# A change to a kernel

A Trainium2 kernel in raw Bass. Each change is traced through the code before it is run; then its result is given, and at the end why.

## The inputs

From the reference program:

~~~python
D_MODEL = 1024
BATCH = 1
SEQ = 512
DEPTH = 2
DEC_BATCH = 8
DEC_SEQ = 8
PAST_LEN = 2048
PAGE_SIZE = 128
N_MIXERS = 2
N_MLA_LAYERS = (DEPTH + N_MIXERS - 1) // N_MIXERS
N_SSM_LAYERS = DEPTH // N_MIXERS
N_HEADS = 16
D_NOPE = 64
D_ROPE = 32
D_V = 64
Q_LORA = 512
KV_LORA = 256
ROPE_THETA = 10000.0
Q_BLOCK = 128
D_IN_MLA = Q_LORA + KV_LORA + D_ROPE
GROUP_SIZE = 16
N_GROUPS = D_MODEL // GROUP_SIZE
STATE_DIM = 64
DT_MIN = 1e-3
DT_MAX = 1e-1
D_FF = 4 * D_MODEL
EPS = 1e-6
kernel_name = "hybrid_mla_s5_decoder_step"
~~~

The reference program's inputs, by name, type and shape:

~~~text
x_prompt: float32 [1, 512, 1024]
x_sample: float32 [8, 8, 1024]
cache_ckv: float32 [1, 160, 128, 256]
cache_kpe: float32 [1, 160, 128, 32]
state_ssm_re: float32 [1, 8, 64, 64]
state_ssm_im: float32 [1, 8, 64, 64]
page_table: int32 [8, 16]
norm_mix: float32 [2, 1024]
norm_mlp: float32 [2, 1024]
norm_final: float32 [1024]
mla_w_in: float32 [1, 1024, 800]
mla_q_norm: float32 [1, 512]
mla_kv_norm: float32 [1, 256]
mla_w_q_up: float32 [1, 512, 1536]
mla_w_kv_up: float32 [1, 256, 2048]
mla_w_o: float32 [1, 1024, 1024]
ssm_a_re: float32 [1, 64, 64]
ssm_a_im: float32 [1, 64, 64]
ssm_log_dt: float32 [1, 64]
ssm_b_re: float32 [1, 64, 64, 16]
ssm_b_im: float32 [1, 64, 64, 16]
ssm_c_re: float32 [1, 64, 16, 64]
ssm_c_im: float32 [1, 64, 16, 64]
ssm_d: float32 [1, 1024]
ssm_w_glu: float32 [1, 1024, 2048]
mlp_w1: float32 [2, 1024, 4096]
mlp_w2: float32 [2, 4096, 1024]
~~~

## The kernel

This version passes the check below. Parts that the changes do not touch are left out, as marked.

~~~python
from contextlib import ExitStack
import math
import concourse.bass as bass
from concourse import mybir
from concourse.alu_op_type import AluOpType as ALU
F32 = mybir.dt.float32
F32R = mybir.dt.float32r
BF16 = mybir.dt.bfloat16
I32 = mybir.dt.int32
ACT = mybir.ActivationFunctionType
AX = mybir.AxisListType
ds = bass.ds
P = 128
D = 1024
KT = D // P
SEQ, DEC_B, DEC_Q = 512, 8, 8
NS = DEC_B * DEC_Q
N = SEQ + NS
HALF = N // 2
# ... lines 20 to 24 left out
BLK = SEQ // P
PAGES, PAGE = 16, 128
PAST = PAGES * PAGE
FF = 4 * D
EPS = 1e-6
# ... lines 30 to 39 left out
CUT = 2
HI, LO = 0, 1
PASSES = ((HI, (HI, LO)), (LO, (HI,)))
V_MIX, V_MLP, V_FIN, V_Q, V_KV, V_D = 0, 16, 32, 40, 44, 46
VROWS = 54
LOW_SPLIT = 4
AHEAD = 2
CREDIT = 1
class Tally:
    def __init__(self, sem):
        self.sem, self.n, self.i, self.stride, self.k = sem, 0, None, 0, 0
    def add(self, k=1):
# ... lines 52 to 65 left out
def build(nc, I, O):
    ctx = ExitStack()
    with ctx:
        def sb(name, shape, dt=F32):
            return ctx.enter_context(nc.sbuf_tensor(name, shape, dt))
        def sem(name):
            return ctx.enter_context(nc.semaphore(name))
# ... lines 73 to 76 left out
        arena, zR = sb_with_parts("arena", [P, 18432], [P, FF // P // 2, 2, N], F32R)
        side, hR = sb_with_parts("side", [P, 2 * KT * N], [P, KT, 2, N], F32R)
        xT = sb("xT", [P, KT, N])
        hT = sb("hT", [P, KT, N])
# ... lines 81 to 84 left out
        ones = sb("ones", [P, P])
# ... lines 86 to 91 left out
        vecs = sb("vecs", [P, VROWS])
        sq = sb("sq", [P, 2, N])
        kpR = sb("kpR", [P, N])
        acc = sb("acc", [P, N])
        rstd = sb("rstd", [P, N])
        tmpa = sb("tmpa", [P, 2, N])
        a8 = sb("a8", [P, 3, GP])
        stat = sb("stat", [P, 36])
# ... lines 100 to 110 left out
        CN = view(2048).rearrange("p (b n) -> p b n", b=DEC_B)
# ... lines 112 to 132 left out
        pages = side[:, 0:8192].rearrange("p (a g n) -> p a g n", a=2, g=PAGES)
        kpeN = sq[:, 0, 0:NS]
        kpeNat = sq[:, 1, 0:(BLK + 1) * ROPE].rearrange("p (t n) -> p t n", n=ROPE)
# ... lines 136 to 141 stand in the diff
        PW = view(20 * GP).rearrange("p (a q) -> p a q", a=20)
        Bn = view(2 * GP * GS).rearrange("p (a q i) -> p a q i", a=2, q=GP)
# ... lines 144 to 170 left out
        bank01 = ctx.enter_context(nc.psum_tensor("bank01", [P, 2, 512], F32))
        bank23 = ctx.enter_context(nc.psum_tensor("bank23", [P, 2, 512], F32))
        bank45 = ctx.enter_context(nc.psum_tensor("bank45", [P, 2, 512], F32))
        bank6 = ctx.enter_context(nc.psum_tensor("bank6", [P, 512], F32))
        bank7 = ctx.enter_context(nc.psum_tensor("bank7", [P, 512], F32))
        pair = [bank01, bank23]
# ... lines 177 to 196 left out
        h_hi, h_lo = sem("h_hi"), sem("h_lo")
        h_lo_v = sem("h_lo_v")
        z_hi, z_lo = sem("z_hi"), sem("z_lo")
        tile_done = sem("tile_done")
        tile_free = sem("tile_free")
        sq_ready = sem("sq_ready")
        sq_used = sem("sq_used")
        ss_done = sem("ss_done")
        var_ready = sem("var_ready")
        rstd_ready = sem("rstd_ready")
        h_ready = sem("h_ready")
# ... lines 208 to 233 left out
        wkvf_in, os_done, os_sb = sem("wkvf_in"), sem("os_done"), sem("os_sb")
# ... lines 235 to 244 left out
        yc_done, yc_sb, yb_done, yb_sb, g_sb = (sem("yc_done"), sem("yc_sb"), sem("yb_done"),
                                                sem("yb_sb"), sem("g_sb"))
# ... lines 247 to 252 stand in the diff
        B_GLU = B_MLP[0] + 64
        B_END = B_MLP[1] + 64
        T_X, T_A = 0, 8
        T_B = T_A + 7
        T_MLP = [T_B + 8, T_B + 8 + 48 + 16]
        T_GLU = T_MLP[0] + 48
# ... lines 259 to 265 stand in the diff
                return 16 * (n // RAW + 1) + (extra if n >= 6 else 0)
            return n * (16 // RAW) + (16 - (16 // RAW) * raw + extra)
        def halves(t):
            return t.rearrange("p (a n) -> p a n", a=2)
        def row(t, m):
            if isinstance(m, int):
                return t[:, m, :]
            return t[:, ds(m, 1), :].rearrange("p o n -> p (o n)")
# ... lines 274 to 284 left out
        def col(w, k0, m):
            return w[:, k0:k0 + 8, m * P:(m + 1) * P] if isinstance(m, int) else w[:, k0:k0 + 8, ds(m * P, P)]
# ... lines 287 to 293 stand in the diff
                                  min_val=0, max_val=I["cache_ckv"].shape[1] - 1)
        UNITS = [(h, blk) for h in range(2) for blk in range(BLK)]
# ... lines 296 to 299 left out
        def _(sp):
            def load_block(n, src, slot=None):
                slot = n % RAW if slot is None else slot
# ... lines 303 to 327 left out
            sp.dma_start(xnat[:, 0:BLK, :], I["x_prompt"][0].rearrange("(t p) n -> p t n", p=P)).then_inc(x_in, 16)
            sp.dma_start(xnat[0:NS, BLK, :], I["x_sample"].rearrange("b q n -> (b q) n")).then_inc(x_in, 16)
# ... lines 330 to 399 left out
            def load_mlp(i):
                for half in range(2):
                    n0 = B_MLP[i] + 32 * half
# ... lines 403 to 415 left out
            sp.wait_ge(blk_done, B_GLU)
# ... lines 417 to 422 left out
            for part in range(2):
                sp.wait_ge(hd_out[part], 16 * 4)
                gs = slice(part * GP, (part + 1) * GP)
                rows = slice(part * D // 2, (part + 1) * D // 2)
                for r in range(T):
                    sp.dma_start(U[GS * r:GS * r + GS, gs, :],
                                 HDR[rows, T - 1 - r, :].rearrange("(g i) c -> i g c", i=GS)).then_inc(u_in[part], 16)
            sp.wait_ge(xs_done, 11)
            sp.dma_start(BC[:, :, :, :], CSD[:, :, :, :]).then_inc(cs_in, 16)
            with sp.Fori(1, 4) as it:
                for s in range(4):
# ... lines 434 to 439 stand in the diff
            pool.sem_inc(z_lo, CREDIT)
            pool.memset(ones[:, :], 1.0).then_inc(ones_set, 1)
            pool.wait_ge(pw_sb, 1)
            pool.wait_ge(c_sb, 1)
            with pool.Fori(0, GP // QC // 2) as i:
                for par in range(2):
# ... lines 446 to 458 left out
                    pool.wait_ge(pstep, c * 2 + 2)
# ... lines 460 to 471 stand in the diff
                pool.tensor_copy(wq[:, :, :, 96:112], wq[:, :, :, 80:96]).then_inc(hw_swap, 1)
# ... lines 473 to 497 left out
            pool.dma_start(O["sample_kpe"].rearrange("a b q n -> (a b q) n"), kpeNat[0:NS, BLK, :]).then_inc(out_sem, 16)
            pool.dma_start(O["prompt_kpe"][0, 0].rearrange("(t p) n -> p t n", p=P), kpeNat[:, 0:BLK, :])\
                .then_inc(out_sem, 16)
            pool.dma_start(O["prompt_ckv"][0, 0].rearrange("(a t p) n -> p a t n", a=2, p=P)[:, 0],
                           ckvNat[:, 0, :, :]).then_inc(out_sem, 16)
            pool.dma_start(O["prompt_ckv"][0, 0].rearrange("(a t p) n -> p a t n", a=2, p=P)[:, 1],
# ... lines 504 to 510 stand in the diff
                    with pool.Fori(0, 8) as it:
                        for s in range(2):
                            pool.wait_ge(z_hi, it * 2 + (z0 + s + 1))
                            apart(pool)
# ... lines 515 to 521 stand in the diff
            pool.wait_ge(mi_zero, 1)
            for r in range(T):
# ... lines 524 to 526 left out
            for k in range(KT):
                pool.wait_ge(h_ready, H_MIX1 + k + 1)
                pool.dma_start(HDR[k * P:(k + 1) * P].rearrange("p s c -> p (s c)"), hT[:, k, :]).then_inc(hd_out[k // 4], 16)
            pool.wait_ge(f_sb, 2)
            for a, part in enumerate(("re", "im")):
                pool.dma_start(O[f"sample_ssm_{part}"][0].rearrange("b g p -> (b g p)")
                               .rearrange("(t m n) -> m t n", m=P, n=P),
# ... lines 534 to 547 stand in the diff
        def _(pe):
            for s in (t_done, pv_done, sc_done, dt_done, ov_done, olt_done, uk_done):
                pe.sem_inc(s, CREDIT)
            pe.sem_inc(kd_done, AHEAD)
            def transpose(out, in_, rows=None):
                k = in_.shape[0]
                b = in_.base_partition()
                return pe.transpose(out, in_, ident[b:b + k, b:b + k])
            pe.wait_ge(const_in, 16 * 11)
            pe.wait_ge(ones_set, 1)
            transpose(bank6[:, 0:VROWS], vrow[0:VROWS, :]).then_inc(vec_done, 1)
            pe.wait_ge(x_in, 32)
            for k in range(KT):
                if k >= 2:
                    pe.wait_ge(tile_free, k - 1)
                for j in range(BLK):
                    transpose(pair[k % 2][:, 0, j * P:(j + 1) * P], xnat[:, j, k * P:(k + 1) * P])
                transpose(pair[k % 2][:, 1, 0:NS], xnat[0:NS, BLK, k * P:(k + 1) * P]).then_inc(tile_done, 1)
            pe.wait_ge(tile_free, 8)
# ... lines 567 to 577 left out
            with pe.Fori(0, GP // QC // 2) as i:
                for par in range(2):
# ... lines 580 to 591 left out
                    for half in range(2):
                        for q in range(QC):
                            for a in range(2):
                                rows = slice(64 * half, 64 * half + 64)
# ... lines 596 to 600 left out
            def sum_squares(n, q_end):
                pe.wait_ge(sq_used, q_end)
                for a in range(2):
                    ins = pe.matmul(bank45[:, a, 0:HALF], ones[:, :], acc[:, a * HALF:(a + 1) * HALF],
                                    start=True, stop=True)
                ins.then_inc(ss_done, 1)
            def block_mm(n, bank, tokens, first, last, s=None, new=None):
                s = n % CUT if s is None else s
                pe.wait_ge(w_hi, n + 1)
                pe.wait_ge(w_lo, n + 1)
                steps = [(k, wp, xp) for k in range(8) for wp, parts in PASSES for xp in parts]
                if new is not None:
                    steps = [(k, wp, HI) for k in range(8) for wp in (HI, LO)] + [(k, HI, LO) for k in range(8)]
                for j, (k, wp, xp) in enumerate(steps):
                    if new is not None and wp == HI and xp == HI:
                        pe.wait_ge(h_hi, new + k + 1)
                    if new is not None and xp == LO:
                        pe.wait_ge(*low_part(new, k))
                    for a in range(2):
                        ins = pe.matmul(bank[:, a, 0:HALF], wR[:, s, wp, k, :],
                                        tokens(k, xp)[:, a * HALF:(a + 1) * HALF],
# ... lines 622 to 627 stand in the diff
                    sum_squares(1, Q_CKV)
                pe.wait_ge(tile_free, T_A + m - 1)
                block_mm(B_A + m, pair[(T_A + m) % 2], from_h, True, True, new=R_A if m == 0 else None)
            pe.wait_ge(var_ready, 2)
            sum_squares(2, Q_MLP0)
            pe.wait_ge(tile_free, T_B)
            pe.wait_ge(h_ready, H_CQ + 4)
# ... lines 635 to 658 left out
            with pe.Fori(0, PAIRS) as p:
# ... lines 660 to 667 left out
                pe.wait_ge(h_ready, H_CKV + 2)
# ... lines 669 to 718 left out
            def group_scores(b, par, g):
# ... lines 720 to 725 left out
                new = b * DEC_Q
# ... lines 727 to 752 left out
            def values(b, par):
# ... lines 754 to 772 left out
                new = CN[0:DEC_Q, b, :] if isinstance(b, int) else CN[0:DEC_Q, ds(b, 1), :].rearrange("p o n -> p (o n)")
                pe.matmul(bank23[:, 0, 0:256], PTN[0:DEC_Q, :], new, start=False, stop=True).then_inc(ov_done, 1)
# ... lines 775 to 780 left out
            pe.wait_ge(h_ready, H_CKV + 2)
            pe.wait_ge(kpe_raw, 1)
            for j in range(BLK):
# ... lines 784 to 787 left out
                transpose(pair[j % 2][:, 0, 256:256 + ROPE], kpR[64:96, j * P:(j + 1) * P]).then_inc(nat_done, 1)
            pe.wait_ge(nat_sb, 4)
            transpose(pair[0][0:NS, 0, 0:ROPE], kpR[64:96, SEQ:N]).then_inc(nat_done, 1)
            for j in range(4):
                for b in (2 * j, 2 * j + 1):
                    for r in range(2):
                        dst = [bank45[:, 0, :], bank45[:, 1, :], bank6[:, :], bank7[:, :]][j]
# ... lines 795 to 809 left out
            for h in range(HEADS):
                for r in range(2):
                    ins = pe.matmul(bank01[64 * (h % 2):64 * (h % 2) + 64, 0, (h // 2) * NS:(h // 2 + 1) * NS],
                                    wkvf[:, r, h * P + NOPE:(h + 1) * P],
                                    OLT[:, r, :, :].rearrange("p b (q h) -> p b q h", h=HEADS)[:, :, :, h],
                                    start=(r == 0), stop=(r == 1))
# ... lines 816 to 822 stand in the diff
                    with pe.Fori(0, 4) as it:
                        for s in range(4):
# ... lines 825 to 841 stand in the diff
            pe.wait_ge(tile_free, T_GLU)
            for a in range(2):
                for t in range(2):
                    ins = transpose(bank6[:, (2 * a + t) * P:(2 * a + t + 1) * P], h0n[:, 2 * a + t, :])
# ... lines 846 to 865 left out
            def chunk_outputs(k):
# ... lines 867 to 869 left out
                for q4 in range(4):
                    for half in range(2):
                        q = 4 * k + q4
                        rows = slice(64 * half, 64 * half + 64)
# ... lines 874 to 894 left out
            for k in range(KT):
                if k + 1 < KT:
                    chunk_outputs(k + 1)
                outputs_by_channel(k)
            pe.wait_ge(yc_sb, KT)
            with pe.Fori(0, 4) as it:
                for s in range(4):
                    if s % 2 == 0:
# ... lines 903 to 922 stand in the diff
                act.sem_inc(s, AHEAD)
            for s in (sig_ready, o_sb, p_exp, sc_sb, dt_sb):
                act.sem_inc(s, CREDIT)
            def copy(out, in_, scale=1.0):
                return act.activation(out, in_, ACT.Copy, scale=scale)
# ... lines 928 to 933 stand in the diff
            act.activation(nat[0:GP, 25, :], nat[0:GP, 23, :], ACT.Exp)
            act.activation(nat[0:GP, 26, :], nat[0:GP, 24, :], ACT.Sin)
            act.activation(nat[0:GP, 27, :], nat[0:GP, 24, :], ACT.Sin, scale=0.5).then_inc(aprep, 1)
            act.wait_ge(const_in, 16 * 11)
            copy(ident16[:, :], ident[:, :]).then_inc(mask_cut, 1)
            copy(cmask16[:, :], cmask[:, :]).then_inc(mask_cut, 1)
            act.wait_ge(vec_done, 1)
            copy(vecs[:, :], bank6[:, 0:VROWS]).then_inc(vec_sb, 1)
            for k in range(KT):
                act.wait_ge(tile_done, k + 1)
                copy(xT[:, k, 0:SEQ], pair[k % 2][:, 0, :])
                copy(xT[:, k, SEQ:N], pair[k % 2][:, 1, 0:NS]).then_inc(tile_free, 1)
                act.wait_ge(tile_free, k + 1)
                if k >= 2:
                    act.wait_ge(sq_used, k - 1)
                act.activation(sq[:, k % 2, :], xT[:, k, :], ACT.Square).then_inc(sq_ready, 1)
# ... lines 950 to 959 left out
            copy(PW[:, 16:20, :].rearrange("p a q -> p (a q)"), bank01[:, 1, 0:4 * GP]).then_inc(pw_sb, 1)
            with act.Fori(0, GP // QC // 2) as i:
                for par in range(2):
# ... lines 963 to 966 left out
                    copy(bstcs[par].rearrange("p a q n -> p a (q n)"), y_banks[par][:, :, :]).then_inc(yt_sb, 1)
                    act.wait_ge(kd_done, c + (1 + AHEAD))
                    for half in range(2):
                        ins = copy(kdc[0:GS, :, half, :],
                                   kd_banks[par][half][0:GS, :].rearrange("p (q n) -> p q n", q=QC))
                    ins.then_inc(kd_sb, 1)
            def cut_block(n, raw=None, place=None):
                raw = n % RAW if raw is None else raw
                place = n % CUT if place is None else place
                q = n // RAW if isinstance(n, int) else None
                act.wait_ge(w_loaded[raw], loads(n, raw))
# ... lines 978 to 991 stand in the diff
                act.wait_ge(blk_done, B_A + m + 1)
                act.wait_ge(sq_used, n - 1)
                src = pair[(T_A + m) % 2][:, :, 0:HALF]
                act.activation(halves(sq[:, n % 2, :]), src, ACT.Square).then_inc(sq_ready, 1)
                copy(halves(cqT[:, m, :] if m < 4 else ckvT[:, m - 4, :]), src).then_inc(tile_free, 1)
            root(1)
            root(2)
            def unit_exp(p, u):
# ... lines 1000 to 1002 left out
                act.activation(probs[u % 3][:, 0:n], score_banks[u % 3][:, 0:n], ACT.Exp,
                               bias=stat[:, u % 3:u % 3 + 1],
                               accum_out=stat[:, 3 + u % 3:4 + u % 3]).then_inc(p_exp, 1)
# ... lines 1006 to 1011 left out
            def head_out(p, h):
                act.wait_ge(pv_done, p * 8 + (4 * h + 4) + CREDIT)
                copy(hT[64 * h:64 * h + 64, ds(p, 1), 0:SEQ].rearrange("p o n -> p (o n)"),
                     bank45[64 * h:64 * h + 64, 0, :]).then_inc(o_sb, 1)
            with act.Fori(0, PAIRS) as p:
                for h in range(2):
                    act.wait_ge(q_done, p * 2 + (h + 1))
                    copy(halves(qT[0:NOPE, h, :]), pair[h][0:NOPE, :, 0:HALF], SCALE).then_inc(qn_sb, 1)
                act.wait_ge(k_done, p + 1)
                copy(kT[0:NOPE, 0, :], bank45[0:NOPE, 0, :]).then_inc(k_sb, 1)
                copy(kT[0:NOPE, 1, :], bank45[NOPE:P, 0, :]).then_inc(k_sb, 1)
                act.wait_ge(uk_done, p + 1 + CREDIT)
                copy(ukT[0:NOPE, :, :].rearrange("p a n -> p (a n)"), bank6[0:NOPE, :]).then_inc(uk_sb, 1)
# ... lines 1025 to 1046 left out
            def scores(b, par):
                for g in range(9):
# ... lines 1049 to 1056 left out
                    copy(S[:, par, g * 256:g * 256 + n], bank45[:, g % 2, 0:n]).then_inc(sc_sb, 1)
            def softmax(b, par):
                act.wait_ge(dm_ready, b + 1)
                act.activation(S[:, par, :], S[:, par, :], ACT.Exp, bias=stat[:, 24 + par:25 + par],
                               accum_out=stat[:, 26 + par:27 + par]).then_inc(d_exp, 1)
            def values(b, par):
                act.wait_ge(ov_done, b + CREDIT)
                for j in range(5):
                    act.wait_ge(dt_done, b * 5 + (j + 1) + CREDIT)
                    bank = [bank6, bank7][j % 2]
                    if j < 4:
                        copy(PT[:, 4 * j:4 * j + 4, :].rearrange("p g n -> p (g n)"), bank[:, :]).then_inc(dt_sb, 1)
                    else:
                        copy(PTN[0:DEC_Q, :], bank[0:DEC_Q, 0:P]).then_inc(dt_sb, 1)
# ... lines 1071 to 1085 left out
            copy(hT[:, :, SEQ:N], bank01[:, 0, :].rearrange("p (k n) -> p k n", k=KT)).then_inc(os_sb, 1)
            def mlp(i):
                for half in range(2):
                    n0, t0, z0 = B_MLP[i] + 32 * half, T_MLP[i] + 24 * half, 32 * i + 16 * half
                    act.wait_ge(tile_free, t0)
                    with act.Fori(0, 4) as it:
                        for s in range(4):
                            n = it * 4 + (n0 + s)
                            cut_block(n + 1, (n0 + s + 1) % RAW, (n0 + s + 1) % CUT)
                            act.wait_ge(blk_done, n + 1)
                            act.wait_ge(z_ready, it * 4 + max(z0 + s - 1, 0) + CREDIT)
                            act.activation(halves(tmpa[:, s % 2, :]), pair[(t0 + s) % 2][:, :, 0:HALF], ACT.Relu)\
                                .then_inc(tile_free, 1)
                            act.wait_ge(z_ready, it * 4 + (z0 + s + 1 + CREDIT))
# ... lines 1100 to 1105 stand in the diff
                                n = it * 4 + (n0 + 2 * j + c)
                                if isinstance(n, int) and n + 1 == B_END:
                                    continue
# ... lines 1109 to 1132 stand in the diff
                src = bank01[:, j % 2, 0:n * 2 * NC].rearrange("p (q a c) -> p q a c", q=n, a=2)
                copy(Z[:, 1:PC, :, 3 * j:3 * j + n].rearrange("p c a q -> p q a c"), src[:, :, :, 0:PC - 1])
                copy(XF[:, :, :, 3 * j:3 * j + n].rearrange("p c a q -> p q a c"), src[:, :, :, PC - 1:NC])\
# ... lines 1136 to 1146 left out
            copy(tmpa[:, 1, 0:512], bank7[:, :]).then_inc(f_sb, 1)
            copy(sq[0:GP, 0, 0:2 * P], bank6[0:GP, 0:2 * P]).then_inc(f_sb, 1)
            for k in range(KT):
                if k + 1 < KT:
                    chunk_outputs(k + 1)
# ... lines 1152 to 1158 stand in the diff
                act.wait_ge(blk_done, B_GLU + 2 * m + 1)
                if m >= 2:
                    act.wait_ge(x_new, m - 1)
                act.activation(halves(tmpa[:, m % 2, :]), pair[T_GLU % 2][:, :, 0:HALF], ACT.Sigmoid)\
# ... lines 1163 to 1179 stand in the diff
                dve.sem_inc(s, CREDIT)
            step = Tally(dstep)
            def own(ins):
                step.add()
                return ins.then_inc(dstep, 1)
            def settle():
                dve.wait_ge(dstep, step.now())
            tt = dve.tensor_tensor
            def clear_acc():
                own(dve.memset(acc[:, :], 0.0))
                settle()
            def add_square(n, place):
                dve.wait_ge(sq_ready, n + 1)
                dve.wait_ge(sq_used, n)
                tt(acc[:, :], acc[:, :], sq[:, place, :], ALU.add).then_inc(sq_used, 1)
            def norm(n, width, tiles, src, dst, v, by_token=False):
                dve.wait_ge(ss_done, n + 1)
# ... lines 1197 to 1203 stand in the diff
                        out = out.rearrange("p (s c) -> p s c", s=T)
                        x = x.rearrange("p (c s) -> p s c", s=T)
# ... lines 1206 to 1215 stand in the diff
                dve.wait_ge(w_hi, n + 1)
                tt(wR[:, place, LO, :, :], wraw[:, raw, :, :], wR[:, place, HI, :, :].bitcast(F32), ALU.subtract)\
# ... lines 1218 to 1305 left out
            with dve.Fori(0, GP // QC // 2) as i:
                step.enter(i, 28)
                for par in range(2):
# ... lines 1309 to 1331 left out
                    tt(flat(CA[:, 0]), tm[:, 0, :], tm[:, 1, :], ALU.subtract).then_inc(ca_ready, 1)
# ... lines 1333 to 1339 stand in the diff
                cut_rest(m + 1)
                add_square(Q_CQ + m, m % 2)
            dve.wait_ge(ss_done, 2)
            own(dve.memset(acc[:, :], 0.0))
# ... lines 1344 to 1348 left out
            dve.wait_ge(blk_done, B_B)
            bank = pair[(T_A + 6) % 2]
            own(tt(halves(tmpa[64:96, 0, :]), bank[64:96, :, 0:HALF], halves(ropek[64:96, :]), ALU.mult))
            tt(halves(tmpa[64:96, 1, :]), bank[96:128, :, 0:HALF], halves(ropek[96:128, :]), ALU.mult)\
                .then_inc(tile_free, 1)
            settle()
            dve.wait_ge(tile_free, T_B)
# ... lines 1356 to 1359 left out
            dve.tensor_copy(kpeN[0:ROPE, :], kpR[64:96, SEQ:N]).then_inc(kpe_raw, 1)
# ... lines 1361 to 1375 left out
            with dve.Fori(0, PAIRS) as p:
                step.enter(p, 4 + 8)
                for h in range(2):
# ... lines 1379 to 1382 left out
                    tt(qT[64:96, h, :], tmpa[64:96, 0, :], tmpa[64:96, 1, :], ALU.add).then_inc(qr_sb, 1)
# ... lines 1384 to 1417 left out
            def values(b, par):
                dve.wait_ge(d_exp, b + 1)
                dve.reciprocal(stat[:, 28 + par:29 + par], stat[:, 26 + par:27 + par]).then_inc(rl_ready, 1)
# ... lines 1421 to 1430 left out
            with dve.Fori(0, DEC_B // 2 - 1) as i:
# ... lines 1432 to 1437 left out
            values(DEC_B - 1, 1)
# ... lines 1439 to 1444 stand in the diff
                    with dve.Fori(0, 4) as it:
                        for s in range(4):
                            n = it * 4 + (n0 + s)
                            cut_rest(n + 1, (n0 + s + 1) % RAW, (n0 + s + 1) % CUT)
                            dve.wait_ge(tile_free, it * 4 + (t0 + s + 1))
                            dve.wait_ge(z_lo, it * 4 + max(z0 + s - 1, 0) + CREDIT)
# ... lines 1451 to 1457 stand in the diff
                            for c in range(2):
                                n = it * 4 + (n0 + 2 * j + c)
                                if isinstance(n, int) and n + 1 == B_END:
# ... lines 1461 to 1467 stand in the diff
                    with dve.Fori(0, 4 - final) as it:
                        down(it)
# ... lines 1470 to 1483 stand in the diff
                own(dve.tensor_copy(E[:, a, 0, :], a8[:, 2 * a, :]))
# ... lines 1485 to 1498 left out
            dve.tensor_copy(Z[:, PC:NC, :, :].rearrange("p b a q -> p a b q"),
                            bank6[:, :].rearrange("p (a b q) -> p a b q", a=2, b=DEC_B)).then_inc(h0_sb, 1)
# ... lines 1501 to 1562 left out
            own(tt(XG[:, 1], XG[:, 1], w[:, 1], ALU.add))
            settle()
            dve.tensor_copy(rstd[:, 0:1], a8[:, 0, 0:1]).then_inc(f_ready, 1)
            for part in range(2):
                dve.wait_ge(hd_out[part], 16 * 4)
            for k in range(KT):
                dve.wait_ge(yb_done, k + 1)
                dve.scalar_tensor_tensor(out=halves(hT[:, k, :]), in0=halves(hT[:, k, :]),
# ... lines 1571 to 1577 stand in the diff
                cut_rest(B_GLU + 2 * m + 2)
                dve.wait_ge(sig_ready, m + 1 + CREDIT)
                dve.wait_ge(blk_done, B_GLU + 2 * m + 2)
                tt(halves(g), halves(g), pair[(T_GLU + 1) % 2][:, :, 0:HALF], ALU.mult).then_inc(tile_free, 2)
# ... lines 1582 to 1592 stand in the diff
        "ssm_c_im", "ssm_d", "ssm_w_glu", "mlp_w1", "mlp_w2"]
_OUTS = [("y_prompt", (1, SEQ, D)), ("y_sample", (DEC_B, DEC_Q, D)),
         ("prompt_ckv", (1, 1, SEQ, KV_D)), ("prompt_kpe", (1, 1, SEQ, ROPE)),
# ... lines 1596 to 1600 left out
    half = ROPE // 2
# ... lines 1602 to 1619 left out
    arrays, ins, outs = {}, {}, {}
# ... lines 1621 to 1623 left out
        ins[name] = nc.dram_tensor(f"in_{name}", a.shape, mybir.dt.from_np(a.dtype), kind="ExternalInput").ap()
# ... lines 1625 to 1629 left out
~~~

## The check

Each version is built for the chip and then run in the instruction-level simulator with its race detector on. The run must end, and the outputs must be finite and agree with the reference within bounds. A version can fail by a data race, a semaphore race, a deadlock, NaN or inf, wrong values, a read of memory that it has not written, or a refusal by the build. The simulator fills memory that was never written with NaN and refuses most reads of bytes that still belong to an earlier tile. The race detector takes semaphore waits and drains, with what follows from them, as order. Queue order serves between TensorE's matmuls and transposes, except in the row-tile case below; on another engine it does not order a compute instruction's write after an earlier compute instruction's read, whatever the distance. It also counts as data races, when nothing orders them, two engines on one PSUM bank and 32-partition quadrant, reads included; two matmuls from different row tiles of one tiling mode into one bank and quadrant; and two Pool instructions in which different Q7 cores both read or both write the same 16 partitions, the cores being counted from each operand's start partition. A wait on an engine's compute instruction covers its earlier compute instructions. Most reads of SBUF or PSUM bytes last written under another tensor's name are refused, padding included.

## Change 1, to the kernel above

~~~diff
--- before.py
+++ after.py
@@ -136,6 +136,9 @@
         ckvNat = tmpa[:, :, 0:512].rearrange("p a (t n) -> p a t n", t=2)
         wkvf = side[:, 0:PAGES * 256].rearrange("p (r n) -> p r n", r=2)
         hid = sq
+        scaled = kpR[:, :]
+        ynat = side[:, 0:(BLK + 1) * D].rearrange("p (t n) -> p t n", n=D)
+        gained = hT[:, 0:2, :]
         offset[0] = 0
         xnat = view((BLK + 1) * D).rearrange("p (t n) -> p t n", n=D)
         nat = view(30 * P).rearrange("p (a n) -> p a n", a=30)
@@ -247,6 +250,8 @@
         f_ready, f_done, f_sb = sem("f_ready"), sem("f_done"), sem("f_sb")
         out_sem, aprep = sem("out_sem"), sem("aprep")
         y_out = sem("y_out")
+        fin_x, fin_t, fin_sb, fin_y, fin_ya = (sem("fin_x"), sem("fin_t"), sem("fin_sb"), sem("fin_y"), sem("fin_ya"))
+        part_add = sem("part_add")
         B_A = 0
         B_B = B_A + 7
         B_MLP = [B_B + 8, B_B + 8 + 64 + 16]
@@ -259,7 +264,7 @@
         T_OUT = T_MLP[1] + 48
         R_A, R_B, R_MLP, R_GLU, R_END = 0, 8, [16, 32], 24, 40
         Q_MIX0, Q_CQ, Q_CKV, Q_MLP0, Q_MIX1, Q_MLP1, Q_FIN, Q_END = 0, 8, 12, 14, 22, 30, 38, 46
-        H_MIX0, H_CQ, H_CKV, H_MLP0, H_MIX1, H_MLP1, H_FIN = 0, 8, 12, 14, 22, 30, 38
+        H_MIX0, H_CQ, H_CKV, H_MIX1 = 0, 8, 12, 14
         def loads(n, raw):
             extra = 32 if raw == 6 % RAW else 0
             if isinstance(n, int):
@@ -287,7 +292,10 @@
         def apart(eng):
             eng.sem_inc(waited, 1)
         def low_part(n0, k):
-            return (h_lo, n0 // 2 + k + 1) if k < LOW_SPLIT else (h_lo_v, n0 // 2 + k - LOW_SPLIT + 1)
+            by_pool, by_vector = {R_A: (0, 0), R_B: (4, 4), R_MLP[0]: (None, 8), R_GLU: (8, 16), R_MLP[1]: (None, 20)}[n0]
+            if by_pool is None:
+                return h_lo_v, by_vector + k + 1
+            return (h_lo, by_pool + k + 1) if k < LOW_SPLIT else (h_lo_v, by_vector + k - LOW_SPLIT + 1)
         def physical(eng, i, par, g):
             at = i * (2 * PAGES) + (par * PAGES + g)
             return eng.value_load(ptab[0:1, at:at + 1] if isinstance(at, int) else ptab[0:1, ds(at, 1)],
@@ -434,6 +442,14 @@
                     load_block(it * 4 + (B_GLU + s), w_glu[:, :, ds(it * (2 * P) + (s // 2) * P + (1 - s % 2) * D, P)],
                                (B_GLU + s) % RAW)
             load_mlp(1)
+            for j in (0, 2, 1, 3, 4):
+                if j in (2, 3):
+                    sp.wait_ge(fin_ya, j - 1)
+                else:
+                    sp.wait_ge(fin_y, {0: 1, 1: 2, 4: 3}[j])
+                dst = O["y_prompt"][0, j * P:(j + 1) * P, :] if j < BLK else O["y_sample"].rearrange("b q n -> (b q) n")
+                rows = P if j < BLK else NS
+                sp.dma_start(dst, ynat[0:rows, j, :]).then_inc(y_out, 16)
         @block.gpsimd
         def _(pool):
             pool.sem_inc(ca_im, CREDIT)
@@ -460,12 +476,12 @@
                     apart(pool)
                     pool.tensor_tensor(CAs[par][:, 1].rearrange("p q k o -> p (q k o)"), tp[:, 0, :], tp[:, 1, :],
                                        ALU.subtract).then_inc(ca_im, 1)
-            def rest_of(n0, mask=None):
+            def rest_of(n0, dst):
                 for k in range(LOW_SPLIT):
                     pool.wait_ge(h_hi, n0 + k + 1)
-                    pool.tensor_tensor(hR[:, k, LO, :], hT[:, k, :], hR[:, k, HI, :].bitcast(F32), ALU.subtract)\
+                    pool.tensor_tensor(dst[:, k, LO, :], hT[:, k, :], dst[:, k, HI, :].bitcast(F32), ALU.subtract)\
                         .then_inc(h_lo, 1)
-            rest_of(R_A)
+            rest_of(R_A, hR)
             with pool.Fori(0, PAIRS) as p:
                 pool.wait_ge(hw_in, p * 96 + 96)
                 apart(pool)
@@ -504,7 +520,7 @@
                            ckvNat[:, 1, :, :]).then_inc(out_sem, 16)
             pool.wait_ge(nat_sb, 9)
             pool.dma_start(O["sample_ckv"][0].rearrange("b q n -> q b n"), CN[0:DEC_Q, :, :]).then_inc(out_sem, 16)
-            rest_of(R_B)
+            rest_of(R_B, zR)
             def rest_of_hidden(i):
                 for half in range(2):
                     z0 = 32 * i + 16 * half
@@ -515,7 +531,6 @@
                             m = it * 2 + s
                             pool.tensor_tensor(part_of(zR, m, LO), hid[:, s, :], part_of(zR, m, HI).bitcast(F32),
                                                ALU.subtract).then_inc(z_lo, 1)
-            rest_of(R_MLP[0])
             rest_of_hidden(0)
             pool.wait_ge(blk_done, B_MLP[0] + 48)
             pool.memset(MI[:, :, :], 0.0).then_inc(mi_zero, 1)
@@ -534,14 +549,8 @@
                                tmpa[:, 1, a * 256:a * 256 + 256].rearrange("p (t n) -> p t n", t=2)).then_inc(out_sem, 16)
                 pool.dma_start(O[f"prompt_ssm_{part}"][0, 0].rearrange("g p -> (g p)").rearrange("(q n) -> q n", n=P),
                                sq[0:GP, 0, a * P:a * P + P]).then_inc(out_sem, 16)
-            rest_of(R_GLU)
-            rest_of(R_MLP[1])
+            rest_of(R_GLU, zR[:, KT:, :, :])
             rest_of_hidden(1)
-            for j in range(BLK + 1):
-                pool.wait_ge(tile_free, T_OUT + j + 1)
-                dst = O["y_prompt"][0, j * P:(j + 1) * P, :] if j < BLK else O["y_sample"].rearrange("b q n -> (b q) n")
-                rows = P if j < BLK else NS
-                pool.dma_start(dst, arena[0:rows, j * D:(j + 1) * D]).then_inc(y_out, 16)
             pool.wait_ge(out_sem, 16 * (5 + 4))
             pool.wait_ge(y_out, 16 * (BLK + 1))
         @block.tensor
@@ -622,6 +631,8 @@
                                         start=(first and j == 0), stop=(last and j == len(steps) - 1))
                 ins.then_inc(blk_done, 1)
             from_h = lambda k, xp: hR[:, k, xp, :]
+            from_o = lambda k, xp: zR[:, k, xp, :]
+            from_g = lambda k, xp: zR[:, KT + k, xp, :]
             sum_squares(0, Q_CQ)
             for m in range(7):
                 if m == 5:
@@ -816,7 +827,7 @@
             ins.then_inc(os_done, 1)
             for m in range(8):
                 pe.wait_ge(tile_free, T_B + m - 1)
-                block_mm(B_B + m, pair[(T_B + m) % 2], from_h, True, True, new=R_B if m == 0 else None)
+                block_mm(B_B + m, pair[(T_B + m) % 2], from_o, True, True, new=R_B if m == 0 else None)
             def mlp(i):
                 for half in range(2):
                     n0, t0, z0 = B_MLP[i] + 32 * half, T_MLP[i] + 24 * half, 32 * i + 16 * half
@@ -825,17 +836,33 @@
                             pe.wait_ge(tile_free, it * 4 + (t0 + s - 1))
                             block_mm(it * 4 + (n0 + s), pair[(t0 + s) % 2], from_h, True, True, (n0 + s) % CUT,
                                      new=R_MLP[i] if half == 0 and s == 0 else None)
-                    pe.wait_ge(z_lo, z0 + 16 + CREDIT)
-                    pe.wait_ge(z_hi, z0 + 16)
                     n0, t0 = n0 + 16, t0 + 16
-                    with pe.Fori(0, 4) as it:
+                    if half == 0:
+                        sum_squares((3, 5)[i], (Q_MIX1, Q_FIN)[i])
+                    def down(it):
                         for s in range(4):
                             if s % 2 == 0:
                                 pe.wait_ge(tile_free, it * 2 + (t0 + s // 2 - 1))
+                            pe.wait_ge(z_lo, z0 + 8 * (s % 2) + 8 + CREDIT)
+                            pe.wait_ge(z_hi, z0 + 8 * (s % 2) + 8)
                             block_mm(it * 4 + (n0 + s), pair[(t0 + s // 2) % 2],
                                      lambda k, xp, c=s % 2: zR[:, 8 * c + k, xp, :],
                                      s % 2 == 0, s % 2 == 1, (n0 + s) % CUT)
-            sum_squares(3, Q_MIX1)
+                            if (i, half) == (1, 1) and s % 2 == 0 and 2 * it + s // 2 >= 1:
+                                tokens_down(2 * it + s // 2 - 1)
+                    if (i, half) == (1, 1):
+                        for it in range(4):
+                            down(it)
+                    else:
+                        with pe.Fori(0, 4) as it:
+                            down(it)
+            def tokens_down(t):
+                pe.wait_ge(fin_x, t + 1)
+                if t >= 2:
+                    pe.wait_ge(fin_sb, t - 1)
+                for j in range(BLK):
+                    transpose(bank45[:, t % 2, j * P:(j + 1) * P], gained[:, t % 2, j * P:(j + 1) * P])
+                transpose([bank6, bank7][t % 2][0:NS, 0:P], gained[:, t % 2, SEQ:N]).then_inc(fin_t, 1)
             mlp(0)
             sum_squares(4, Q_MLP1)
             pe.wait_ge(h0_in, 32)
@@ -903,20 +930,15 @@
                         pe.wait_ge(sig_ready, it * 2 + (s // 2 + CREDIT))
                     else:
                         pe.wait_ge(tile_free, it * 4 + (T_GLU + s - 1))
-                    block_mm(it * 4 + (B_GLU + s), pair[(T_GLU + s) % 2], from_h, True, True, (B_GLU + s) % CUT,
+                    block_mm(it * 4 + (B_GLU + s), pair[(T_GLU + s) % 2], from_g, True, True, (B_GLU + s) % CUT,
                              new=R_GLU if s == 0 else None)
-            sum_squares(5, Q_FIN)
             mlp(1)
-            sum_squares(6, Q_END)
-            for j in range(BLK + 1):
-                pe.wait_ge(tile_free, T_OUT + j - 1)
-                rows = P if j < BLK else NS
-                for k in range(KT):
-                    if j == 0:
-                        pe.wait_ge(h_ready, H_FIN + k + 1)
-                    ins = transpose(pair[j % 2][0:rows, k // 4, (k % 4) * P:(k % 4 + 1) * P],
-                                    hT[:, k, j * P:j * P + rows])
-                ins.then_inc(tile_done, 1)
+            tokens_down(KT - 1)
+            pe.wait_ge(sq_used, Q_END)
+            for j in range(BLK):
+                pe.matmul(bank01[:, 0, j:j + 1], acc[:, j * P:(j + 1) * P], ones[:, 0:1], start=True, stop=True)
+            pe.matmul(bank01[0:NS, 0, BLK:BLK + 1], acc[:, SEQ:N], ones[:, 0:1], start=True, stop=True)\
+                .then_inc(ss_done, 1)
         @block.scalar
         def _(act):
             for s in (yt_sb, kd_sb):
@@ -928,6 +950,9 @@
             def root(n):
                 act.wait_ge(var_ready, n + 1)
                 act.activation(rstd[:, :], rstd[:, :], ACT.Sqrt).then_inc(rstd_ready, 1)
+            def cut_scaled(m, v):
+                act.activation(hR[:, m, HI, :], xT[:, m, :], ACT.Identity, scale=vecs[:, v + m:v + m + 1])\
+                    .then_inc(h_hi, 1)
             act.wait_ge(a_in, 16 * 3)
             act.activation(nat[0:GP, 2, 2:4], nat[0:GP, 2, 0:2], ACT.Exp).then_inc(aprep, 1)
             act.wait_ge(dprep, 1)
@@ -978,14 +1003,14 @@
                 if not (isinstance(n, int) and n < CUT):
                     act.wait_ge(blk_done, n - CUT + 1)
                 act.activation(wR[:, place, HI, :, :], wraw[:, raw, :, :], ACT.Copy).then_inc(w_hi, 1)
-            def cut_tokens(n0, ready, r0):
+            def cut_tokens(dst, ready, r0):
                 for k in range(KT):
                     act.wait_ge(ready, r0 + k + 1 if r0 is not None else 1)
-                    act.activation(hR[:, k, HI, :], hT[:, k, :], ACT.Copy).then_inc(h_hi, 1)
+                    act.activation(dst[:, k, HI, :], hT[:, k, :], ACT.Copy).then_inc(h_hi, 1)
             cut_block(0)
             root(0)
             act.wait_ge(prep_left, GP // QC + AHEAD)
-            cut_tokens(R_A, h_ready, H_MIX0)
+            cut_tokens(hR, h_ready, H_MIX0)
             for m in range(6):
                 n = Q_CQ + m
                 cut_block(m + 1)
@@ -1100,6 +1125,7 @@
                             act.activation(part_of(zR, it * 4 + s, HI), hid[:, s % 2, :], ACT.Copy).then_inc(z_hi, 1)
                     n0, t0 = n0 + 16, t0 + 16
                     q0 = (Q_MIX1, Q_FIN)[i]
+                    final = (i, half) == (1, 1)
                     def down(it):
                         for j in range(2):
                             for c in range(2):
@@ -1109,24 +1135,36 @@
                                 cut_block(n + 1, (n0 + 2 * j + c + 1) % RAW, (n0 + 2 * j + c + 1) % CUT)
                             if half == 1:
                                 act.wait_ge(tile_free, it * 2 + (t0 + j + 1))
+                                if final:
+                                    t = it * 2 + j
+                                    if t >= 2:
+                                        act.wait_ge(fin_t, t - 1)
+                                    act.activation(gained[:, j, :], xT[:, t, :], ACT.Identity,
+                                                   scale=vecs[:, V_FIN + t:V_FIN + t + 1]).then_inc(fin_x, 1)
                                 act.wait_ge(sq_used, it * 2 + (q0 + j - 1))
                                 act.activation(sq[:, j, :], row(xT, it * 2 + j), ACT.Square).then_inc(sq_ready, 1)
-                    final = (i, half) == (1, 1)
-                    with act.Fori(0, 4 - final) as it:
-                        down(it)
+                                if final and it * 2 + j >= 1:
+                                    tokens_down(it * 2 + j - 1)
                     if final:
-                        down(3)
-            cut_tokens(R_B, os_sb, None)
+                        for it in range(4):
+                            down(it)
+                    else:
+                        with act.Fori(0, 4) as it:
+                            down(it)
+            def tokens_down(t):
+                act.wait_ge(fin_t, t + 1)
+                copy(ynat[:, 0:BLK, t * P:(t + 1) * P], bank45[:, t % 2, :].rearrange("p (t n) -> p t n", t=BLK))
+                copy(ynat[0:NS, BLK, t * P:(t + 1) * P], [bank6, bank7][t % 2][0:NS, 0:P]).then_inc(fin_sb, 1)
             act.wait_ge(out_sem, 16 * 5)
+            cut_tokens(zR, os_sb, None)
             for m in range(KT):
                 cut_block(B_B + m + 1)
                 act.wait_ge(tile_free, T_B + m + 1)
+                cut_scaled(m, V_MLP)
                 act.wait_ge(sq_used, Q_MLP0 + m - 1)
                 act.activation(sq[:, m % 2, :], xT[:, m, :], ACT.Square).then_inc(sq_ready, 1)
+            mlp(0)
             root(3)
-            cut_tokens(R_MLP[0], h_ready, H_MLP0)
-            mlp(0)
-            root(4)
             for j in range(11):
                 n = min(3, GP - 3 * j)
                 act.wait_ge(xs_done, j + 1)
@@ -1152,7 +1190,7 @@
                 act.wait_ge(yb_sb, k + 1)
                 act.activation(hT[:, k, :], hT[:, k, :], ACT.Gelu_apprx_tanh).then_inc(g_sb, 1)
             act.wait_ge(yc_done, KT)
-            cut_tokens(R_GLU, g_sb, 0)
+            cut_tokens(zR[:, KT:, :, :], g_sb, 0)
             act.wait_ge(out_sem, 16 * 9)
             for m in range(KT):
                 cut_block(B_GLU + 2 * m + 1)
@@ -1163,17 +1201,19 @@
                     .then_inc(sig_ready, 1)
                 cut_block(B_GLU + 2 * m + 2)
                 act.wait_ge(x_new, m + 1)
+                cut_scaled(m, V_MLP + 8)
                 act.wait_ge(sq_used, Q_MLP1 + m - 1)
                 act.activation(sq[:, m % 2, :], xT[:, m, :], ACT.Square).then_inc(sq_ready, 1)
-            root(5)
-            cut_tokens(R_MLP[1], h_ready, H_MLP1)
+            act.activation(stat[:, 35:36], ones[:, 0:1], ACT.Sqrt)
             mlp(1)
-            root(6)
-            for j in range(BLK + 1):
-                rows = P if j < BLK else NS
-                act.wait_ge(tile_done, 8 + j + 1)
-                copy(arena[0:rows, j * D:(j + 1) * D].rearrange("p (a n) -> p a n", a=2), pair[j % 2][0:rows, :, :])\
-                    .then_inc(tile_free, 1)
+            act.wait_ge(var_ready, 5)
+            act.activation(stat[:, 0:BLK], stat[:, 0:BLK], ACT.Sqrt)
+            act.activation(stat[0:NS, BLK:BLK + 1], stat[0:NS, BLK:BLK + 1], ACT.Sqrt).then_inc(rstd_ready, 1)
+            tokens_down(KT - 1)
+            act.wait_ge(rstd_ready, 5)
+            act.wait_ge(fin_sb, KT)
+            for j in (2, 3):
+                act.activation(ynat[:, j, :], ynat[:, j, :], ACT.Copy, scale=stat[:, j:j + 1]).then_inc(fin_ya, 1)
         @block.vector
         def _(dve):
             for s in (ql_sb, olt_sb, ca_ready, z_ready):
@@ -1197,7 +1237,7 @@
                 own(dve.tensor_scalar(halves(rstd[:, :]), bank45[:, :, 0:HALF], 1.0 / width, EPS, ALU.mult, ALU.add))
                 settle()
                 dve.reciprocal(rstd[:, :], rstd[:, :]).then_inc(var_ready, 1)
-                dve.wait_ge(rstd_ready, n + 1)
+                dve.wait_ge(rstd_ready, n + 1 if n < 3 else n)
                 for k in range(tiles):
                     out, x, r = dst[:, k, :], src[:, k, :], rstd[:, :]
                     if by_token:
@@ -1206,10 +1246,22 @@
                         r = r.rearrange("p (c s) -> p s c", s=T)
                     dve.scalar_tensor_tensor(out=out, in0=x, scalar=vecs[:, v + k:v + k + 1], in1=r,
                                              op0=ALU.mult, op1=ALU.mult).then_inc(h_ready, 1)
-            def rest_of(n0):
+            def inverse(n):
+                dve.wait_ge(ss_done, n + 1)
+                own(dve.tensor_scalar(halves(rstd[:, :]), bank45[:, :, 0:HALF], 1.0 / D, EPS, ALU.mult, ALU.add))
+                settle()
+                own(dve.reciprocal(rstd[:, :], rstd[:, :]))
+                settle()
+            def rest_of(n0, dst):
                 for k in range(LOW_SPLIT, KT):
                     dve.wait_ge(h_hi, n0 + k + 1)
-                    tt(hR[:, k, LO, :], hT[:, k, :], hR[:, k, HI, :].bitcast(F32), ALU.subtract).then_inc(h_lo_v, 1)
+                    tt(dst[:, k, LO, :], hT[:, k, :], dst[:, k, HI, :].bitcast(F32), ALU.subtract).then_inc(h_lo_v, 1)
+            def rest_scaled(n0, k, v):
+                if k >= LOW_SPLIT:
+                    dve.wait_ge(h_hi, n0 + k + 1)
+                    dve.scalar_tensor_tensor(out=hR[:, k, LO, :], in0=xT[:, k, :], scalar=vecs[:, v + k:v + k + 1],
+                                             in1=hR[:, k, HI, :].bitcast(F32), op0=ALU.mult, op1=ALU.subtract)\
+                        .then_inc(h_lo_v, 1)
             def cut_rest(n, raw=None, place=None):
                 raw = n % RAW if raw is None else raw
                 place = n % CUT if place is None else place
@@ -1333,7 +1385,7 @@
                 step.leave(GP // QC // 2)
             cut_rest(0)
             norm(0, D, KT, xT, hT, V_MIX)
-            rest_of(R_A)
+            rest_of(R_A, hR)
             own(dve.memset(acc[:, :], 0.0))
             settle()
             for m in range(4):
@@ -1439,6 +1491,11 @@
             def residual(m, j):
                 x = row(xT, m)
                 tt(halves(x), halves(x), pair[j][:, :, 0:HALF], ALU.add).then_inc(tile_free, 1)
+            def residual_scaled(m, j, k):
+                x = row(xT, m)
+                tt(halves(scaled), pair[j][:, :, 0:HALF], halves(rstd[:, :]), ALU.mult).then_inc(part_add, 1)
+                dve.wait_ge(part_add, k + 1)
+                tt(x, x, scaled, ALU.add).then_inc(tile_free, 1)
             def mlp(i):
                 for half in range(2):
                     n0, t0, z0 = B_MLP[i] + 32 * half, T_MLP[i] + 24 * half, 32 * i + 16 * half
@@ -1451,7 +1508,9 @@
                             tt(hid[:, s % 2, :], tmpa[:, s % 2, :], tmpa[:, s % 2, :], ALU.mult).then_inc(z_ready, 1)
                     n0, t0 = n0 + 16, t0 + 16
                     q0 = (Q_MIX1, Q_FIN)[i]
-                    if half == 1:
+                    if half == 0:
+                        inverse((3, 5)[i])
+                    else:
                         clear_acc()
                     def down(it):
                         for j in range(2):
@@ -1461,7 +1520,7 @@
                                     continue
                                 cut_rest(n + 1, (n0 + 2 * j + c + 1) % RAW, (n0 + 2 * j + c + 1) % CUT)
                             dve.wait_ge(blk_done, it * 4 + (n0 + 2 * j + 2))
-                            residual(it * 2 + j, (t0 + j) % 2)
+                            residual_scaled(it * 2 + j, (t0 + j) % 2, it * 2 + (16 * i + 8 * half + j))
                             if half == 1:
                                 add_square(it * 2 + (q0 + j), j)
                     final = (i, half) == (1, 1)
@@ -1470,14 +1529,13 @@
                     if final:
                         down(3)
             clear_acc()
-            rest_of(R_B)
+            rest_of(R_B, zR)
             for m in range(KT):
                 cut_rest(B_B + m + 1)
                 dve.wait_ge(blk_done, B_B + m + 1)
                 residual(m, (T_B + m) % 2)
+                rest_scaled(R_MLP[0], m, V_MLP)
                 add_square(Q_MLP0 + m, m % 2)
-            norm(3, D, KT, xT, hT, V_MLP)
-            rest_of(R_MLP[0])
             mlp(0)
             norm(4, D, KT, xT, hT, V_MIX + 8, by_token=True)
             for a in range(2):
@@ -1571,7 +1629,7 @@
                                          scalar=vecs[:, V_D + k:V_D + k + 1], in1=bank45[:, :, 0:HALF],
                                          op0=ALU.mult, op1=ALU.add).then_inc(yb_sb, 1)
             clear_acc()
-            rest_of(R_GLU)
+            rest_of(R_GLU, zR[:, KT:, :, :])
             for m in range(KT):
                 g = tmpa[:, m % 2, :]
                 cut_rest(B_GLU + 2 * m + 1)
@@ -1582,11 +1640,21 @@
                 dve.wait_ge(tile_free, T_GLU + 2 * m + 2)
                 x = xT[:, m, :].rearrange("p (c s) -> p s c", s=T)
                 tt(x, x, g.rearrange("p (s c) -> p s c", s=T), ALU.add).then_inc(x_new, 1)
+                rest_scaled(R_MLP[1], m, V_MLP + 8)
                 add_square(Q_MLP1 + m, m % 2)
-            norm(5, D, KT, xT, hT, V_MLP + 8)
-            rest_of(R_MLP[1])
             mlp(1)
-            norm(6, D, KT, xT, hT, V_FIN)
+            dve.wait_ge(ss_done, 7)
+            own(dve.tensor_scalar(stat[:, 0:BLK], bank01[:, 0, 0:BLK], 1.0 / D, EPS, ALU.mult, ALU.add))
+            own(dve.tensor_scalar(stat[0:NS, BLK:BLK + 1], bank01[0:NS, 0, BLK:BLK + 1], 1.0 / D, EPS, ALU.mult, ALU.add))
+            settle()
+            own(dve.reciprocal(stat[:, 0:BLK], stat[:, 0:BLK]))
+            dve.reciprocal(stat[0:NS, BLK:BLK + 1], stat[0:NS, BLK:BLK + 1]).then_inc(var_ready, 1)
+            dve.wait_ge(rstd_ready, 5)
+            dve.wait_ge(fin_sb, KT)
+            for j in (0, 1):
+                dve.tensor_scalar(ynat[:, j, :], ynat[:, j, :], stat[:, j:j + 1], None, ALU.mult).then_inc(fin_y, 1)
+            dve.tensor_scalar(ynat[0:NS, BLK, :], ynat[0:NS, BLK, :], stat[0:NS, BLK:BLK + 1], None, ALU.mult)\
+                .then_inc(fin_y, 1)
 _INS = ["x_prompt", "x_sample", "cache_ckv", "cache_kpe", "state_ssm_re", "state_ssm_im", "page_table",
         "norm_mix", "norm_mlp", "norm_final", "mla_w_in", "mla_q_norm", "mla_kv_norm", "mla_w_q_up",
         "mla_w_kv_up", "mla_w_o", "ssm_a_re", "ssm_a_im", "ssm_log_dt", "ssm_b_re", "ssm_b_im", "ssm_c_re",
~~~

### Trace

1. The hunks in order.
- Views: `scaled` over kpR, `ynat` over side (5*1024 columns), `gained` over hT tiles 0 and 1.
- Semaphores: fin_x, fin_t, fin_sb, fin_y, fin_ya, part_add are new. H_MIX1 becomes 14, and the H_MLP and H_FIN names go.
- `low_part`: a table gives the Pool and Vector bases of h_lo and h_lo_v per group.
- SP: five output stores from ynat.
- Pool: `rest_of` takes a destination, the calls for R_MLP[0] and R_MLP[1] go, and so do the output stores.
- PE: `from_o` and `from_g` read zR. `sum_squares(3)` and `(5)` move between up and down projections, `tokens_down` is added, and ss_done 7 comes from narrow matmuls into bank01.
- ACT: `cut_scaled` writes hR HI from xT, `cut_tokens` takes a destination, and the roots change.
- DVE: `inverse`, `rest_scaled`, `residual_scaled`, and a final scaling of ynat. norm(3), norm(5) and norm(6) and their rest_of calls go.

2. Group bases for h_hi. cut_tokens for R_A gives 8 and R_B gives 8, reaching 16. `cut_scaled(m, V_MLP)` gives 8 for R_MLP[0] = 16, reaching 24. R_GLU = 24 reaches 32, and R_MLP[1] = 32 reaches 40. The bases agree with the increments in issue order.

3. The h_lo counts. Pool runs rest_of for R_A, R_B and R_GLU, four increments each: 4, 8, 12. The table's Pool bases are 0, 4 and 8, so the last waits are 4, 8 and 12. These close.

4. The h_lo_v counts for R_A and R_B. Vector's `for k in range(LOW_SPLIT, KT)` gives four each, so 4 and then 8. PE waits `by_vector + k - LOW_SPLIT + 1`, with last values 4 and 8. Both groups close exactly, with no surplus.

5. Output projection with the new destination. ACT now runs `act.wait_ge(out_sem, 16 * 5)` before `cut_tokens(zR, os_sb, None)`. Could zR overwrite CN, which the sample_ckv store still reads? The five Pool stores (sample_kpe, prompt_kpe, two prompt_ckv, sample_ckv) each add 16, so 80 means that all of them have landed. The zR writes of Pool and Vector follow h_hi, hence this wait. PE's reads of CN precede os_done and so os_sb. That closes for the printed users of the arena.

6. The loop over m in the output projection, m = 0. PE finishes block B_B. Vector waits for blk_done B_B+1 and runs residual, which takes tile_free to T_B+1. ACT waits for that value, then `cut_scaled(0, V_MLP)` writes hR[:, 0, HI], and h_hi becomes 17. hR lies in side, which held wkvf. PE's wkvf reads come before block B_B on its queue, and its completion covers the earlier ones, so the write is ordered. PE reads zR here rather than hR, so no operand of a running block is overwritten.

7. rest_scaled in that loop, by hand. Its body sits under `if k >= LOW_SPLIT:`, with LOW_SPLIT = 4.
- m = 0, 1, 2, 3: nothing is issued and h_lo_v stays 8.
- m = 4: Vector waits for h_hi >= 16+4+1 = 21, which cut_scaled(4) supplies; h_lo_v becomes 9.
- m = 5, 6, 7: h_lo_v becomes 10, 11, 12.
The waits inside this loop (h_hi, sq_ready, blk_done, w_hi) are each met by ACT or PE work that does not wait for later Vector work, and sq_used by Vector's own earlier adds, so the loop ends.

8. Who writes the low parts of tiles 0 to 3 for R_MLP[0]? The Pool line `rest_of(R_MLP[0])` is removed. Vector's `rest_of(R_MLP[0])` is removed as well, and it never covered k < 4. No printed instruction produces hR[:, 0:4, LO] for this group.

9. What does PE demand? The first block of mlp(0) passes `new=R_MLP[0]`, that is 16. In `low_part`, `R_MLP[0]: (None, 8)` makes by_pool None, so `return h_lo_v, by_vector + k + 1`. The waits are 9, 10, ..., 16 for k = 0 to 7. In `steps` the HI passes come first and then `(k, HI, LO)` for k = 0 to 7. Waits 9 to 12 (k = 0 to 3) are met after step 7. The wait for k = 4 needs 13, and the count is 12.

10. Can another increment of h_lo_v lift it? The printed starting credits are PE's own list, yt_sb and kd_sb with AHEAD, ACT's five, Pool's ca_im and z_lo, Vector's ql_sb, olt_sb, ca_ready, z_ready. None is h_lo_v. The next Vector increment is `rest_of(R_GLU, ...)`, after mlp(0). Vector in mlp(0) first does cut_rest for the next weight block, then waits for `tile_free` of the first hidden tile. ACT raises that only after `blk_done, n + 1` for the block on which PE is stuck. So Vector waits for ACT, ACT for PE and PE for Vector. The next table base, 16 for R_GLU, also shows that eight increments were expected where four are made.

11. Does the wait at k = 0 to 3 let PE read stale data first? h_lo_v reaching 9 to 12 comes from tiles 4 to 7, while hR tiles 0 to 3 LO still hold what was last there. Pages and wkvf occupied side under that other name, so those operands would be stale, and a foreign-name read might be refused before the hang. side spans 2*KT*N = 9216 columns, and tile k covers 2N = 1152. Tile 0 LO lies at columns 576 to 1151, inside wkvf (0 to 4095) and pages (0 to 8191). hR and side are two names for one buffer made by sb_with_parts, whose lines are left out, so how that read is judged cannot be settled from the print. The passing code already moves between these names after a full rewrite, but here the rewrite is missing.

12. Correction to the order in step 11: the k = 0 low matmul is issued before the k = 4 wait, so a refusal there would come first if the two names are separately tracked. If they are views of one allocation, the values are merely stale and the hang is what is met.

13. The rest, briefly. inverse(3) waits for ss_done 4 from sum_squares(3), after the first up projection; it is not reached. R_MLP[1] has the same shortage: base 20, last wait 28, only four increments. part_add counts 0, 8, 16 and 24 as bases, consistent with eight per half. The final stores wait for fin_y 1, 2, 3 and fin_ya 1, 2, which match their producers.

14. Weighing. The shortage in h_lo_v is certain on every schedule: 12 increments against a wait of 13. The read of old side bytes in hR just before it is the rival, and it depends on unseen lines. The forecast is a hang in the first block of the first MLP, with a refused stale read as the second possibility.

Verdict before the run: it deadlocks (chance of passing: 2 in 100).

### Result

The version read memory that it had not written, or went out of bounds.

~~~text
RuntimeError: Attempt to read data for sbuf tensor side_parts_50 (id: 9) accessed memory that's potentially conflicting with
  - side (line 70, 
~~~

## Trying a fix

Step 8 found it, and step 11 named the read. The cut message gives `side_parts_50` (id 9), likely hR's name, against bytes of `side` (line 70): `if k >= LOW_SPLIT:` leaves LO tiles 0 to 3 unwritten. Vector must supply all eight, also for R_MLP[1].

~~~diff
--- before.py
+++ after.py
@@ -1258,9 +1258,8 @@
                     tt(dst[:, k, LO, :], hT[:, k, :], dst[:, k, HI, :].bitcast(F32), ALU.subtract).then_inc(h_lo_v, 1)
             def rest_scaled(n0, k, v):
-                if k >= LOW_SPLIT:
-                    dve.wait_ge(h_hi, n0 + k + 1)
-                    dve.scalar_tensor_tensor(out=hR[:, k, LO, :], in0=xT[:, k, :], scalar=vecs[:, v + k:v + k + 1],
-                                             in1=hR[:, k, HI, :].bitcast(F32), op0=ALU.mult, op1=ALU.subtract)\
-                        .then_inc(h_lo_v, 1)
+                dve.wait_ge(h_hi, n0 + k + 1)
+                dve.scalar_tensor_tensor(out=hR[:, k, LO, :], in0=xT[:, k, :], scalar=vecs[:, v + k:v + k + 1],
+                                         in1=hR[:, k, HI, :].bitcast(F32), op0=ALU.mult, op1=ALU.subtract)\
+                    .then_inc(h_lo_v, 1)
             def cut_rest(n, raw=None, place=None):
                 raw = n % RAW if raw is None else raw
~~~

Every LO tile is now written before its read, and h_lo_v runs 8, 16, 20, 28, matching the table's bases 8, 16 and 20. The added waits need only `cut_scaled` of the same tile, which follows `tile_free` or `x_new`, both raised earlier by Vector, so no cycle appears. The risk is a second fault in the parts not yet reached, the scaled residual or the final stores; the printed counts there close. Chance of passing: 80 in 100.

The patched version passed the check.

The run confirms that unguarded writes of tiles 0 to 3 end the refusal and that the check meets no second fault; the patched version was not run on a chip. Reading `side_parts_50` as hR's name rests on left-out lines. The patch cures the fault and gives up nothing of the change. Pool could write those tiles instead, but the `None` entries in `low_part` and the bases that count on eight Vector increments would then have to change too.

## Why change 1 failed

The deciding rule is the check's: most reads of bytes last written under another tensor's name are refused. Before the change Pool's `rest_of(R_MLP[0])` rewrote tiles 0 to 3 under hR's name, and PE's `h_lo` waits held the reads until then. On a chip (not run) the code shows stale operands and then a wait for 13 with the count at 12, so a run would hang.

The trace in hindsight. Step 14 and the verdict went wrong. Step 11 found the stale LO tiles and left open how the read is judged, since the lines of `sb_with_parts` are left out. Step 12 rightly said that "a refusal there would come first if the two names are separately tracked". Step 14 still ranked the hang first, calling the stale read dependent on unseen lines. The check says: "Most reads of SBUF or PSUM bytes last written under another tensor's name are refused, padding included", and the message treats `side_parts_50` and `side` as two tensors, which the printed lines alone do not prove. Since the waits for 9 to 12 pass, the refusal precedes the wait for 13.

Step 8 and the counts of steps 9 and 10 stand. The shortage that step 13 found for R_MLP[1], with base 20 and last wait 28, has the same cause. The patched version lacks it: the unguarded helper serves both groups.

To carry over. When a change moves the writing of a buffer's parts to another engine, check that every part that is read has been written under the name that is read since the last write under another name. Then order the consumer's operations: a stale read whose waits are met comes before a later wait that can never be met.
